# A change to a kernel

A Trainium2 kernel in raw Bass. Each change is traced through the code before it is run; then its result is given, and at the end why.

## The inputs

From the reference program:

~~~python
D_MODEL = 1024
BATCH = 1
SEQ = 256
DEPTH = 2
GRID_W = 64
CTX_LEN = 256
N_HEADS = 16
N_KV_HEADS = 4
HEAD_DIM = 64
GROUP = N_HEADS // N_KV_HEADS
ROPE_THETA = 10000.0
Q_BLOCK = 128
CONV_WIDTH = 3
SC_WIDTH = D_MODEL
DN_HEADS = 8
DN_DIM = 128
DN_CHUNK = 64
D_FF = 2816
N_BRANCH = 3
N_SUB = 3
EPS = 1e-6
ATT_Q = N_HEADS * HEAD_DIM
ATT_KV = N_KV_HEADS * HEAD_DIM
DN_W = DN_HEADS * DN_DIM
BRANCH_W = ATT_Q
SPLIT_SIZES = (ATT_Q, ATT_KV, ATT_KV, SC_WIDTH, SC_WIDTH, SC_WIDTH, 3 * DN_W, DN_W, DN_HEADS, DN_HEADS, DN_HEADS, DN_HEADS, N_BRANCH * D_MODEL)
D_IN_PROJ = ATT_Q + 2 * ATT_KV + 3 * SC_WIDTH + 4 * DN_W + 4 * DN_HEADS + N_BRANCH * D_MODEL
kernel_name = 'hybrid_dit_gqa_shortconv_gdn_macaron'
_drawn_inputs = setup_inputs
def setup_inputs(seed: int = 0) -> dict:
    key = jax.random.key(seed)
    ks = jax.random.split(key, 24)
    f32 = jnp.float32
    D = D_MODEL
    def nrm(k, shape, scale):
        return jax.random.normal(k, shape, f32) * scale
    dt = jnp.exp(jax.random.uniform(ks[17], (DEPTH, 2, DN_HEADS), f32, math.log(1e-3), math.log(1e-1)))
    return {
        'x': nrm(ks[0], (BATCH, SEQ, D), 1.0),
        'c': nrm(ks[1], (BATCH, D), 1.0),
        'ctx': nrm(ks[2], (BATCH, CTX_LEN, D), 1.0),
        'c_ctx': nrm(ks[3], (D,), 1.0),
        'w_ada': nrm(ks[4], (DEPTH, D, 3 * N_SUB * D), 0.5 * D ** -0.5),
        'b_ada': nrm(ks[5], (DEPTH, 3 * N_SUB * D), 0.02),
        'norm_g': 1.0 + nrm(ks[6], (DEPTH, N_SUB, D), 0.05),
        'ffn_w1': nrm(ks[7], (DEPTH, 2, D, D_FF), D ** -0.5),
        'ffn_w3': nrm(ks[8], (DEPTH, 2, D, D_FF), D ** -0.5),
        'ffn_w2': nrm(ks[9], (DEPTH, 2, D_FF, D), D_FF ** -0.5),
        'w_in': nrm(ks[10], (DEPTH, D, D_IN_PROJ), D ** -0.5),
        'b_in': nrm(ks[11], (DEPTH, D_IN_PROJ), 0.02),
        'q_norm_g': 1.0 + nrm(ks[12], (DEPTH, HEAD_DIM), 0.05),
        'k_norm_g': 1.0 + nrm(ks[13], (DEPTH, HEAD_DIM), 0.05),
        'sc_conv': nrm(ks[14], (DEPTH, CONV_WIDTH, SC_WIDTH), CONV_WIDTH ** -0.5),
        'dn_conv': nrm(ks[15], (DEPTH, CONV_WIDTH, 3 * DN_W), CONV_WIDTH ** -0.5),
        'dn_a_log': jnp.log(jax.random.uniform(ks[16], (DEPTH, 2, DN_HEADS), f32, 1.0, 16.0)),
        'dn_dt_bias': dt + jnp.log(-jnp.expm1(-dt)),
        'dn_norm_g': 1.0 + nrm(ks[18], (DEPTH, DN_DIM), 0.05),
        'w_br': nrm(ks[19], (DEPTH, N_BRANCH, BRANCH_W, D), BRANCH_W ** -0.5),
        'w_out': nrm(ks[20], (DEPTH, D, D), D ** -0.5),
        'final_norm_g': 1.0 + nrm(ks[21], (D,), 0.05),
    }
def setup_inputs(seed=0):
    import zlib
    import numpy as np
    out = dict(_drawn_inputs(seed))
    spreads = {}
    factors = {'ctx': 2.742, 'b_in': 4.514, 'q_norm_g': 8.0, 'k_norm_g': 8.0, 'dn_norm_g': 7.252}
    for name, (base, spread) in spreads.items():
        noise = np.random.default_rng([zlib.crc32(name.encode()), seed]).standard_normal(out[name].shape)
        drawn = base * np.exp(spread * noise) if base else spread * noise
        out[name] = __import__('jax').numpy.asarray(drawn.astype(out[name].dtype))
    for name, factor in factors.items():
        out[name] = (out[name] * factor).astype(out[name].dtype)
    return out
~~~

## The kernel

This version passes the check below. Parts that the changes do not touch are left out, as marked.

~~~python
from contextlib import ExitStack, contextmanager
import numpy as np
import concourse.bass as bass
from concourse import mybir
D = 1024
KT = D // 128
SEQ, CTX = 256, 256
T = CTX + SEQ
TC = T // 128
DEPTH = 2
HD = 64
NH, NKV = 16, 4
DNH = 8
# ... lines 14 to 23 left out
V_KV = 0
# ... lines 25 to 29 left out
CV = 6
# ... lines 31 to 41 stand in the diff
C_LV = 644
# ... lines 43 to 46 left out
NC = C_S4 + 32
R_AB, R_DT, R_AL = 0, 32, 48
# ... lines 49 to 55 stand in the diff
    def take(key, nblocks):
# ... lines 57 to 78 stand in the diff
                take(("br", l, 0), 3)
# ... lines 80 to 104 stand in the diff
    P = plan()
    NB = P["blocks"]
    ctx = ExitStack()
    with ctx:
        def sb(name, shape, dt=f32):
            return ctx.enter_context(nc.sbuf_tensor(name, shape, dt))
        def sem(name):
            return ctx.enter_context(nc.semaphore(name))
# ... lines 113 to 116 left out
        uh = sb("uh", [128, KT, T], f32r)
        ul = sb("ul", [128, KT, T], f32r)
        bh = sb("bh", [128, KT, T], f32r)
        bl = sb("bl", [128, KT, T], f32r)
        m = sb("m", [128, KT * T])
        cst = sb("cst", [128, NC])
        vec = sb("vec", [128, NV])
        rows = sb("row_vectors", [128, DEPTH, NR])
        kraw = sb("kraw", [128, T])
        idr = sb("idr", [128, 128], f32r)
        nidr = sb("nidr", [128, 128], f32r)
# ... lines 128 to 133 stand in the diff
        hv = sb("hv", [128, HV])
        hb = sb("hb", [128, HBN])
# ... lines 136 to 138 left out
        lmat = sb("lmat", [128, 2, 512])
        gcr = sb("gc_row", [128, 2, 512])
        XTf = sb("xtf", [128, 2, 512])
        gpre = sb("gate_pre", [128, 512])
        hgc = sb("hgc", [128, 8])
        bank = [ctx.enter_context(nc.psum_tensor(f"bank{i}", [128, 512], f32)) for i in range(8)]
# ... lines 145 to 148 left out
        def s_(a, n):
            return scr[:, a:a + n]
        nsq = s_(0, 1024).rearrange("p (a t) -> p a t", a=2)
        nvar, nrs = s_(1024, 512), s_(1536, 512)
        nacc = s_(2048, 512)
# ... lines 154 to 167 stand in the diff
        ktok = s_(3596, 512)
        vtok = s_(4108, 512)
# ... lines 170 to 202 left out
        pair_done = [sem("pair_done0"), sem("pair_done1")]
        consts_loaded, vecs_loaded, h_loaded, wab_loaded = (sem(n) for n in (
            "consts_loaded", "vecs_loaded", "h_loaded", "wab_loaded"))
        setup_act, setup_dve = sem("setup_act"), sem("setup_dve")
        ada_in = [sem(f"ada_in{k}") for k in range(2)]
# ... lines 208 to 214 stand in the diff
            "sq_ready", "sq_used", "var_ready", "rstd_ready", "ut_ready", "uh_ready", "u_ready"))
        sil_ready, hid_hi, hid_ready = sem("sil_ready"), sem("hid_hi"), sem("hid_ready")
        wab_reloaded, ab_acc, ab_flat = sem("wab_reloaded"), sem("ab_acc"), sem("ab_flat")
        ab_sum, ab_z, ab_exp, g_ready, gc_sum, gc_exp, tab_ready = (sem(n) for n in (
# ... lines 219 to 221 left out
        E = {n: sem(n) for n in (
            "hv_ready", "hb_ready", "hgc_ready", "pre_ready", "tap_ready", "conv_ready", "silu_ready", "hsq_ready",
            "l2_sum", "l2_var", "l2_rstd", "kn_ready", "qn_ready", "k_turned", "v_turned", "ktok_ready", "vtok_ready",
            "gram", "kq_sum", "kq_ready", "gs_ready", "dm_ready", "dt_ready", "eg_ready", "qt_ready", "it_ready",
            "at_ready", "atr_ready", "a_turned", "l_ready", "pm_ready", "q_sum", "qi_sum", "qtr_ready",
            "x_ready", "xt_ready", "lx_sum", "sm_ready", "xf_sum", "xf_ready",
# ... lines 228 to 230 left out
        A = {n: sem(n) for n in (
            "a_x", "a_sq", "a_sum", "a_var", "a_rstd", "a_norm", "a_swap", "a_done", "a_vx", "a_vturn", "a_vtok",
            "s_sum", "s_max", "s_exp", "s_scaled", "s_turned", "s_pt", "s_pv", "att_hi", "att_low")}
        C = {n: sem(n) for n in ("c_vec", "c_p4", "c_out", "c_hi", "c_ready", "br_gate", "mh_ready", "mx_ready")}
        out_ready, out_stored = sem("out_ready"), sem("out_stored")
        block = ctx.enter_context(nc.Block())
# ... lines 237 to 255 left out
        def have(eng, s, n):
            eng.wait_ge(s, n + 1)
        def conds(c0):
            return [(k, a, b) for k, a, b in ((0, 0, CTX), (1, CTX, T)) if a >= c0]
        def bc(ap, n, w):
            return ap.rearrange("p (a w) -> p a w", a=1).broadcast_to([128, n, w])
        def c4d(ap):
# ... lines 263 to 275 stand in the diff
                   (3, 0), (3, 1), (3, 2), (3, 3))
# ... lines 277 to 295 left out
        def _(sp):
            sp.dma_start(cst[:, 0:C_FIRST], consts_in[:, 0:C_FIRST]).then_inc(consts_loaded, 16)
            sp.dma_start(vec[:, :], vecs_in).then_inc(vecs_loaded, 16)
            def load(b, j):
                if isinstance(b, int) and b == 0:
                    sp.wait_ge(ada_used, 5 + j)
                sp.dma_start(raw[:, j:j + 1, :], stream[ds(4 * b + j, 1), :, :].rearrange("g p n -> p g n")).then_inc(raw_in[j], 16)
            def load_lead(n):
# ... lines 304 to 313 stand in the diff
            for j in range(4):
                load(0, j)
            sp.dma_start(cst[:, C_FIRST:NC], consts_in[:, C_FIRST:NC]).then_inc(tables_loaded, 16)
# ... lines 317 to 342 stand in the diff
                sp.dma_start(out.rearrange("(k p) t -> p k t", p=128)[:, t, :], m3[:, t, 0:SEQ]).then_inc(out_stored, 16)
            sp.wait_ge(out_stored, 16 * KT)
# ... lines 345 to 376 left out
        def _(act):
# ... lines 378 to 387 left out
            def rsqrt(out_, in_, ready):
                steps.do(act.activation(out_, in_, ACT.Ln))
                steps.sync()
                act.activation(out_, out_, ACT.Exp, scale=-0.5).then_inc(ready, 1)
            act.sem_inc(ada_row, 1)
            act.wait_ge(consts_loaded, 16)
            act.activation(idr[:, :], ident, ACT.Copy)
            act.activation(nidr[:, :], ident, ACT.Copy, scale=-1.0).then_inc(setup_act, 1)
# ... lines 396 to 405 stand in the diff
                    wait(act, sq_used, 2 * n)
# ... lines 407 to 457 left out
            def ffn(l, f):
                c0 = CTX if l == DEPTH - 1 and f == 1 else 0
                occ = 2 * l + f
                tile0 = occ * FT
                if f == 1 and l + 1 < DEPTH:
                    act.wait_ge(C["mx_ready"], 8 * (l + 1))
# ... lines 464 to 479 stand in the diff
                            split(B + 1, 2 * k + 1)
                            have(act, pair_done[k], G + 1)
                            act.activation(bh[:, ds(2 * i + k, 1), c0:T].rearrange("p a t -> p (a t)"), hbuf[:, k, c0:T],
                                           ACT.Copy).then_inc(hid_hi, 1)
# ... lines 484 to 491 left out
                        continue
# ... lines 493 to 498 stand in the diff
            def ab_rates(l):
# ... lines 500 to 588 left out
            def head(l, b, follow):
# ... lines 590 to 642 left out
                    gate_in(l, b)
# ... lines 644 to 650 stand in the diff
                prep_in(l, 0, 1)
                act.wait_ge(E["pre_ready"], 3 * l * DNH + 2)
                act.sem_inc(pair_done[0], 1)
# ... lines 654 to 694 left out
            def first_gates(l):
                B, _ = P[("gates", l)]
                c0 = CTX if l == DEPTH - 1 else 0
                for t in range(4):
                    act.wait_ge(panel_done, 4 * B + t + 1)
                    act.activation(kept[:, t, c0:T], bank[t][:, c0:T], ACT.Sigmoid,
                                   bias=vec[:, l * NVL + V_GZ + t:l * NVL + V_GZ + t + 1]).then_inc(C["br_gate"], 1)
                    if t % 2:
                        act.wait_ge(C["br_gate"], 24 * l + t + 1)
                        act.sem_inc(pair_done[t // 2], 1)
                    split(B + 1, t)
# ... lines 706 to 727 stand in the diff
# ... lines 728 to 787 left out
            def conv(l):
                B0, G0 = P[("conv", l)]
                c0 = CTX if l == DEPTH - 1 else 0
                with steps.loop(0, 2, 0) as i:
                    B = B0 + 3 * i
                    n0 = 8 * l + 4 * i
                    for t in range(4):
# ... lines 795 to 799 left out
                        act.activation(c4[:, c0:T], bank[q % 4][:, c0:T], ACT.Identity,
                                       bias=cvec[:, t * CV:t * CV + 1]).then_inc(C["c_p4"], 1)
# ... lines 802 to 804 left out
                        act.activation(bh[:, ds(4 * i + t, 1), c0:T].rearrange("p a t -> p (a t)"), cz[:, t % 2, c0:T],
                                       ACT.Copy).then_inc(C["c_hi"], 1)
            def project_out(l):
                B0, G0 = P[("out", l)]
# ... lines 809 to 814 stand in the diff
                    act.activation(uh[:, t, c0:T], m3[:, t, c0:T], ACT.Copy).then_inc(C["mh_ready"], 1)
                last_residual(B0, G0, 3 * l + 2)
            act.wait_ge(h_loaded, 16)
# ... lines 818 to 823 left out
            for l in range(DEPTH):
                if l:
                    norm(3 * l, l, 0)
# ... lines 827 to 832 stand in the diff
# ... lines 833 to 846 left out
        def _(dve):
            steps = Steps(dve, dve_step)
            stt = dve.scalar_tensor_tensor
            def split(B, j):
                if isinstance(B, int) and B >= NB:
# ... lines 852 to 879 stand in the diff
                    stt(out=normA[:, :, :], in0=mod[:, sc:sc + 8, :], scalar=1.0, in1=g, op0=ALU.add,
# ... lines 881 to 900 left out
            def first_sums():
                for t in range(1, KT - 1):
                    dve.wait_ge(sq_ready, t + 1)
                    wait(dve, sq_added, t - 1)
                    dve.tensor_tensor(nacc, nacc, nsq[:, t % 2, :], ALU.add).then_inc(sq_added, 1)
            def first_scaled():
                dve.wait_ge(rstd_ready, 1)
                for t in range(KT):
# ... lines 909 to 915 stand in the diff
                def affine(t):
                    dve.tensor_scalar(first_nut[:, t, CTX:T], first_nut[:, t, CTX:T], normA[:, t, 1:2], mod[:, t, 1:2],
                                      ALU.mult, ALU.add).then_inc(first_aff, 1)
# ... lines 919 to 927 left out
            def last_residual(B0, G0, n, c0):
                for i in range(2):
                    for j in range(4):
                        t = 4 * i + j
                        dve.wait_ge(panel_done, 4 * (B0 + i) + j + 1)
                        for k, a, b in conds(c0):
                            last = stt(out=h[:, t, a:b], in0=bank[j][:, a:b], scalar=hgate[:, t, k:k + 1],
                                       in1=h[:, t, a:b], op0=ALU.mult, op1=ALU.add)
                        last.then_inc(pair_done[j // 2] if j % 2 else res_ready, 1)
# ... lines 937 to 943 stand in the diff
                    for k, a, b in conds(c0):
                        t = t0 + j
                        hh = h[:, ds(t, 1), a:b].rearrange("p a t -> p (a t)")
                        last = stt(out=hh, in0=bank[j][:, a:b], scalar=hgate[:, ds(t, 1), k:k + 1].rearrange("p a t -> p (a t)"),
# ... lines 948 to 979 stand in the diff
                    B0, G0 = P[("down", l, f, p)]
                    have(dve, pair_done[1], G0)
                    if p == 0:
                        gates(l, 2 * f)
# ... lines 984 to 991 stand in the diff
            q3 = lambda a: q(a).rearrange("p (c n) -> p c n", c=TC)
            def ab_logits(l):
                row = lambda a, n: rows[:, l, a:a + n].rearrange("p (c n) -> p c n", c=1).broadcast_to([128, TC, n])
# ... lines 995 to 1207 left out
            def heads(l):
                B0 = P[("head", l)][0]
                if l == 0:
# ... lines 1211 to 1218 stand in the diff
                split(B0 + 1, 0)
# ... lines 1220 to 1236 left out
            def m_low(l, t):
                c0 = CTX if l == DEPTH - 1 else 0
                dve.wait_ge(C["mh_ready"], 8 * l + t + 1)
                dve.tensor_tensor(ul[:, t, c0:T], m3[:, t, c0:T], uh[:, t, c0:T].bitcast(f32), ALU.subtract).then_inc(C["mx_ready"], 1)
            def branch(l, r):
# ... lines 1242 to 1248 stand in the diff
                        split(B + 1, 2 * k)
                        if last and k:
                            for t in range(KT - 1):
                                m_low(l, t)
                        dve.wait_ge(panel_done, 4 * B + 2 * k + 2)
                        t0 = 2 * i + k + (2 if r == 0 else 0)
                        dve.wait_ge(C["br_gate"], n0 + t0 + 1)
                        mt = m3[:, ds(t0, 1), c0:T].rearrange("p a t -> p (a t)")
                        if r == 0:
                            dve.tensor_tensor(mt, sil[:, k, c0:T], bank[2 * k + 1][:, c0:T], ALU.mult).then_inc(pair_done[k], 1)
                        else:
                            steps.do(dve.tensor_tensor(hbuf[:, k, c0:T], sil[:, k, c0:T], bank[2 * k + 1][:, c0:T], ALU.mult))
# ... lines 1261 to 1272 stand in the diff
                            dve.tensor_copy(vt[:, j, :, :].rearrange("p c f -> p (c f)"),
# ... lines 1274 to 1399 left out
            def project_out(l):
# ... lines 1401 to 1404 left out
                last_residual(B0, G0, 3 * l + 2, c0)
# ... lines 1406 to 1417 stand in the diff
                else:
# ... lines 1419 to 1432 left out
        def _(pe):
            mm = pe.matmul
            def panel(B, j, xh, xl, c0, kts=KT, ready=None, lo=0, hi=None):
                hi = 3 * kts if hi is None else hi
                if lo == 0:
                    pe.wait_ge(lo_ready, 4 * B + j + 1)
                w = lambda t, a: a[:, j, 128 * t:128 * t + 128]
                for n in range(lo, hi):
                    t, r = n // 3, n % 3
                    if ready is not None and r == 0:
                        pe.wait_ge(ready[0], ready[1] + t + 1)
                    a, x = ((whi, xh), (whi, xl), (wlo, xh))[r]
                    last = mm(bank[j][:, c0:T], w(t, a), x[:, t, c0:T], start=n == 0, stop=n == 3 * kts - 1)
                if hi == 3 * kts:
                    last.then_inc(panel_done, 1)
# ... lines 1448 to 1479 stand in the diff
                wait(pe, var_ready, n)
                mm(bank[6][:, c0:T], ones, nacc[:, c0:T], start=True, stop=False).then_inc(sq_used, 1)
# ... lines 1482 to 1490 left out
            def last_products(B0, G0, n, xh, xl, c0, kts=KT, ready=None, tile=None):
                for i in range(2):
                    for j in range(4):
# ... lines 1494 to 1496 left out
                            continue
# ... lines 1498 to 1509 stand in the diff
                        pair_free(G, j)
                    panel(B, j, uh, ul, c0s[j], ready=(u_ready, 8 * n) if j == 0 else None, lo=3 * t, hi=3 * t + 3)
            def ffn(l, f, n):
                c0 = CTX if l == DEPTH - 1 and f == 1 else 0
# ... lines 1514 to 1543 stand in the diff
                        step(i, False)
# ... lines 1545 to 1739 left out
            def square_sum(l, b, n, at=0):
                a = (CTX if l == DEPTH - 1 else 0) if n else 0
                pe.wait_ge(E["hsq_ready"], 2 * (l * DNH + b) + n + 1)
                mm(bank[at + n][:, a:T], ones, hsq[:, n, a:T], start=True, stop=True).then_inc(E["l2_sum"], 1)
            def heads(l, n):
                B0, G0 = P[("head", l)]
# ... lines 1746 to 1752 stand in the diff
                    first_panels(B0, G0, c0s, n, [(t, 0), (t, 1)])
# ... lines 1754 to 1756 left out
# ... lines 1757 to 1770 stand in the diff
# ... lines 1771 to 1777 left out
# ... lines 1778 to 1800 stand in the diff
                        panel(B0, j, bh, bl, c0)
# ... lines 1802 to 1966 left out
def _panels(w):
    k, mm = w.shape
    p = w.reshape(k // 128, 128, mm // 128, 128).transpose(2, 1, 0, 3)
    if k < 1024:
        p = np.concatenate([p, np.zeros((p.shape[0], 128, 8 - k // 128, 128), np.float32)], 2)
# ... lines 1972 to 1988 stand in the diff
# ... lines 1989 to 2019 left out
def _fm(v):
    return v.reshape(-1, 128).T
def _vectors(c, c_ctx, b_ada, norm_g, b_in, q_norm_g, k_norm_g, sc_conv, dn_conv, dn_norm_g, final_norm_g):
    v = np.zeros((128, NV), np.float32)
    for l in range(DEPTH):
        L, b = l * NVL, b_in[l]
        def put(at, x):
            v[:, L + at:L + at + x.shape[1]] = x
# ... lines 2028 to 2037 left out
        for n in range(KT):
# ... lines 2039 to 2041 left out
            put(at + 3, sc_conv[l][:, 128 * n:128 * n + 128].T)
        for r, br in enumerate((2, 0, 1)):
# ... lines 2044 to 2050 stand in the diff
    return v
# ... lines 2052 to 2058 left out
def kernel(**inputs):
# ... lines 2060 to 2062 left out
    arrays = {
# ... lines 2064 to 2066 left out
                                          "dn_conv", "dn_norm_g", "final_norm_g"))),
# ... lines 2068 to 2073 stand in the diff
    out = nc.dram_tensor("out", (D, SEQ), mybir.dt.float32, kind="ExternalOutput").ap()
    gcd = nc.dram_tensor("gc_rows", (DEPTH * DNH, 1024), mybir.dt.float32, kind="Internal").ap()
# ... lines 2076 to 2078 left out
~~~

## The check

Each version is built for the chip and then run in the instruction-level simulator with its race detector on. The run must end, and the outputs must be finite and agree with the reference within bounds. A version can fail by a data race, a semaphore race, a deadlock, NaN or inf, wrong values, a read of memory that it has not written, or a refusal by the build. The simulator fills memory that was never written with NaN and refuses most reads of bytes that still belong to an earlier tile.

## Change 1, to the kernel above

~~~diff
--- before.py
+++ after.py
@@ -31,11 +31,11 @@
 V_GZ = V_CONV + KT * CV
 V_NG = V_GZ + 24
 V_DNG = V_NG + 24
-V_ADA = V_DNG + 1
-NVL = V_ADA + 72
+NVL = V_DNG + 1
 V_FG = 2 * NVL
 V_C = V_FG + KT
-NV = V_C + 2 * KT
+V_ADA = V_C + 2 * KT
+NV = V_ADA + 2 * 72
 C_ID, C_OFF, C_ONE, C_SEL = 0, 128, 256, 384
 C_FIRST = 388
 C_BLK, C_PERM = 388, 516
@@ -49,7 +49,7 @@
 NR = 64
 HB_G, HB_GC, HB_NEG, HB_BETA, HB_KD, HB_TOT = range(6)
 HBN = 48
-ADA_GROUPS = 18
+MODS = 72
 LEADS = 4
 def plan():
     at, blk = {}, 0
@@ -57,22 +57,26 @@
         nonlocal blk
         at[key] = (blk, blk)
         blk += nblocks
-    groups, steps = LEADS, []
-    def ride(key, n):
-        nonlocal groups
-        at[key] = (groups, n)
-        for i in range(n):
-            steps.append((groups + i, blk + i, i == 0 and key[-1] == 0))
-        groups += n
+    used = []
+    def tiles_in(key, first, n, per, places):
+        at[key] = len(used) - per * first
+        for i in range(first, n):
+            used.extend((blk + i + b, j) for b, j in places)
+    up_places = ((2, 1), (2, 2), (2, 3), (3, 0))
+    down_places = ((2, 2), (3, 0))
     for l in range(DEPTH):
         for f in range(2):
             for p, tiles in enumerate(PIECES):
                 n = tiles // 2
-                ride(("rides", l, f, p), n if (f == 0 or (l == 0 and p == 0)) else 0)
+                if (l, f) == (0, 1) and p == 0:
+                    at["second"] = len(used)
+                if (l, f) != (1, 1):
+                    tiles_in(("up_tiles", l, f, p), 1 if p == 0 else 0, n, 4, up_places)
                 take(("up", l, f, p), n)
+                if (l, f) == (0, 0) and p < 2:
+                    tiles_in(("down_tiles", p), 0, 2, 2, down_places)
                 take(("down", l, f, p), 2)
             if f == 0:
-                ride(("ada1", l, 0), 1)
                 take(("head", l), DNH)
                 take(("kv", l), 1)
                 take(("gates", l), 1)
@@ -80,25 +84,19 @@
                 take(("q", l), 2)
                 take(("br", l, 1), 4)
                 take(("conv", l), 6)
-                ride(("rides", l, "br"), 4 if l == 0 else 0)
                 take(("br", l, 2), 4)
                 take(("out", l), 2)
-    assert groups == DEPTH * ADA_GROUPS
+    assert len(used) == DEPTH * MODS - 4 * LEADS
     at["blocks"] = blk
     loads = {}
-    free = (0, 3)
-    for g, b, lead in steps:
-        if g == at[("rides", 0, "br")][0]:
-            free = (at[("br", 0, 1)][0], 0)
-        for k in range(2):
-            loads.setdefault(free, []).append(2 * g + k)
-            if lead:
-                free = (max(b + 1, 1), 2 + k)
-            else:
-                free = (b + 2, 2 * k)
+    for q in range(len(used)):
+        free = (0, 3) if q < 2 else used[q - 2]
+        if q - at["second"] in (0, 1):
+            free = (at[("conv", 0)][0] + 1, 0)
+        loads.setdefault(free, []).append(q)
     at["ada_loads"] = loads
     return at
-def build(nc, stream, h_in, vecs_in, rows_in, wab_in, consts_in, gcd, out):
+def build(nc, stream, h_in, vecs_in, rows_in, wab_in, consts_in, cond_in, gcd, out):
     f32, f32r = mybir.dt.float32, mybir.dt.float32r
     ALU, ACT, AX = mybir.AluOpType, mybir.ActivationFunctionType, mybir.AxisListType
     ds = bass.ds
@@ -128,6 +126,7 @@
         cstat = sb("cstat", [128, KT, 32])
         adaw = sb("ada_raw", [128, 2, 1024])
         mod = sb("mod", [128, DEPTH * 72, 2])
+        msum = sb("mod_sum", [128, 2, 2])
         normA = sb("normA", [128, KT, 2])
         hgate = sb("hgate", [128, KT, 2])
         tab = sb("tab", [128, DNH, HBN])
@@ -154,14 +153,15 @@
         nut = m[:, 1024:3072].rearrange("p (a t) -> p a t", a=4)
         sil = s_(3072, 1024).rearrange("p (a t) -> p a t", a=2)
         hbuf = s_(4096, 1024).rearrange("p (a t) -> p a t", a=2)
-        arow, arow_mixer = s_(5120, 256), m[:, 3072:3328]
+        arow = s_(5120, 256)
         SM = m[:, 2048:3072]
         abT = m[:, 1536:2048]
         first_nut = m[:, :].rearrange("p (a t) -> p a t", a=KT)
         flat = lambda x: x[:, :, :].rearrange("p d t -> p (d t)")
         lead_slots = [*(m[:, 1024 * k:1024 * k + 1024] for k in range(4)), *(raw[:, j, :] for j in range(4)), adaw[:, 0, :], adaw[:, 1, :],
                       flat(lmat), flat(gcr), flat(XTf), s_(2560, 1024), s_(3584, 1024), adaw[:, 0, :]]
-        ada_slots = [adaw[:, 0, :], adaw[:, 1, :]]
+        cond = (flat(lmat), flat(gcr))
+        product = (flat(XTf), s_(5120, 1024))
         pre = s_(0, 3 * 516).rearrange("p (j s t) -> p j s t", j=3, s=2)
         qkv = s_(1548, 1536).rearrange("p (j t) -> p j t", j=3)
         gate = s_(3084, 512)
@@ -208,7 +208,7 @@
         lead_in = [sem(f"lead_in{n}") for n in range(4 * LEADS)]
         tables_loaded, first_aff = sem("tables_loaded"), sem("first_aff")
         ada_used = sem("ada_used")
-        ada_row, ada_turned, mod_ready = (sem(n) for n in ("ada_row", "ada_turned", "mod_ready"))
+        ada_row, ada_turned, mod_sums = (sem(n) for n in ("ada_row", "ada_turned", "mod_sums"))
         res_ready, norm_gain, aff_ready = sem("res_ready"), sem("norm_gain"), sem("aff_ready")
         sq_added = sem("sq_added")
         sq_ready, sq_used, var_ready, rstd_ready, ut_ready, uh_ready, u_ready = (sem(n) for n in (
@@ -263,13 +263,6 @@
             return ap.rearrange("p (c t) -> p c t", c=TC)
         def norm_conds(n):
             return CTX if n >= 3 * DEPTH - 1 else 0
-        def lead(l, j):
-            if j == 1:
-                return P[("ada1", l, 0)][0]
-            g0, rides = P[("rides", l, j // 2, 0)]
-            return g0 if rides else None
-        def lead_after(n):
-            return lead(n // 3, n % 3) if n < 3 * DEPTH else None
         FIRST = ([(t, j) for j0 in (0, 2) for t in range(4) for j in (j0, j0 + 1)],
                  [(t, j) for t in range(4, KT) for j in (0, 1)], [(t, 2) for t in range(4, KT)], [(t, 3) for t in range(4, KT)])
         OPENING = ((0, 0), (0, 1), (1, 0), (1, 1), (0, 2), (1, 2), (2, 0), (2, 1), (2, 2), (0, 3), (1, 3), (2, 3),
@@ -304,10 +297,9 @@
                 if n == 4 * LEADS - 1:
                     sp.wait_ge(ada_used, 9)
                 sp.dma_start(lead_slots[n], stream[4 * NB + n, :, :]).then_inc(lead_in[n], 16)
-            def load_ada(q):
-                for s in range(2):
-                    sp.wait_ge(ada_used, (4 * LEADS, 10)[s] if isinstance(q, int) and q == 2 * LEADS else 2 * q + s - 1)
-                    sp.dma_start(adaw[:, s:s + 1, :], stream[ds(4 * NB + 2 * q + s, 1), :, :].rearrange("g p n -> p g n")).then_inc(ada_in[s], 16)
+            def load_ada(q, s):
+                sp.wait_ge(ada_used, 4 * LEADS + (0 if isinstance(q, int) and q < 2 else q - 1))
+                sp.dma_start(adaw[:, s:s + 1, :], stream[ds(4 * NB + 4 * LEADS + q, 1), :, :].rearrange("g p n -> p g n")).then_inc(ada_in[s], 16)
             sp.dma_start(h[:, :, :], h_in.rearrange("(k p) t -> p k t", p=128)).then_inc(h_loaded, 16)
             for n in range(4 * LEADS):
                 load_lead(n)
@@ -317,26 +309,28 @@
             sp.dma_start(rows[:, :, :].rearrange("p l n -> p (l n)"), rows_in).then_inc(wab_loaded, 16)
             after = P["ada_loads"]
             for q in after[(0, 3)]:
-                load_ada(q)
+                load_ada(q, q % 2)
             def pattern(b):
                 return [(j, q) for j in range(4) for q in after.get((b, j), [])]
+            def moved(pat, by):
+                return [(j, q + by) for j, q in pat]
             def block(b, todo):
                 for j in range(4):
                     sp.wait_ge(lo_ready, 4 * (b - 1) + j + 1)
                     load(b, j)
-                    for at, q in todo:
+                    for at, q, s in todo:
                         if at == j:
-                            load_ada(q)
+                            load_ada(q, s)
             b = 1
             while b < NB:
-                n = 1
-                while b + n < NB and pattern(b + n) == [(j, q + 2 * n) for j, q in pattern(b)]:
+                pat, n = pattern(b), 1
+                while b + n < NB and pattern(b + n) == moved(pat, len(pat) * n):
                     n += 1
                 if n == 1:
-                    block(b, pattern(b))
+                    block(b, [(j, q, q % 2) for j, q in pat])
                 else:
                     with sp.Fori(b, b + n) as i:
-                        block(i, [(j, q + 2 * (i - b)) for j, q in pattern(b)])
+                        block(i, [(j, q + len(pat) * (i - b), q % 2) for j, q in pat])
                 b += n
             for t in range(KT):
                 sp.wait_ge(out_ready, t + 1)
@@ -396,10 +390,10 @@
             act.wait_ge(vecs_loaded, 16)
             act.wait_ge(setup_dve, 1)
             act.activation(cstat[:, :, 0:2], vec[:, V_C:V_C + 16].rearrange("p (k c) -> p k c", c=2), ACT.Silu).then_inc(setup_act, 1)
-            def ada_evac(g, row=arow):
+            def ada_evac(g):
                 act.wait_ge(ada_used, 4 * g + 4)
                 have(act, ada_turned, g)
-                act.activation(row, bank[4][:, 0:256], ACT.Copy).then_inc(ada_row, 1)
+                act.activation(arow, bank[4][:, 0:256], ACT.Copy).then_inc(ada_row, 1)
             def square(n, t):
                 c0 = norm_conds(n)
                 if t == 0:
@@ -464,16 +458,16 @@
                     act.dma_start(wab, wab_in[:, (l + 1) * KT * 32:(l + 2) * KT * 32]).then_inc(wab_reloaded, 16)
                 for p, tiles in enumerate(PIECES):
                     B0, G0 = P[("up", l, f, p)]
-                    g0, rides = P[("rides", l, f, p)]
                     act.wait_ge(panel_done, 4 * B0)
                     def step(i, first):
                         B, G, n0 = B0 + i, G0 + i, tile0 + 2 * i
-                        if rides and first:
-                            ada_evac(g0)
                         for k in range(2):
                             split(B + 1, 2 * k)
-                            if rides and k and not first:
-                                ada_evac(g0 + i)
+                            if first and k == 0 and occ < 2:
+                                act.wait_ge(h_loaded, 32 * (occ + 1) + 16)
+                                for n in range(2):
+                                    last = act.activation(cond[n], cond[n], ACT.Silu)
+                                last.then_inc(setup_act, 1)
                             act.wait_ge(panel_done, 4 * B + 2 * k + 1)
                             have(act, pair_done[k], G)
                             act.activation(sil[:, k, c0:T], bank[2 * k][:, c0:T], ACT.Silu).then_inc(sil_ready, 1)
@@ -493,6 +487,9 @@
                     with act.Fori(0, 2) as i:
                         for j in range(4):
                             split(B0 + i + 1, j)
+            def load_cond():
+                for n in range(2):
+                    act.dma_start(cond[n], cond_in[n:n + 1, :].broadcast_to([128, 1024])).then_inc(h_loaded, 16)
             def ab_rows(l):
                 act.wait_ge(ab_acc, l + 1)
                 act.activation(abT, bank[6][:, :], ACT.Copy).then_inc(ab_flat, 1)
@@ -644,7 +641,6 @@
                 output_and_front(l, b, True, follow)
             def heads(l):
                 B0 = P[("head", l)][0]
-                ada_evac(lead(l, 1), arow_mixer)
                 ab_rows(l)
                 prep_in(l, 0, 0)
                 prep_tap(l, 0, 0)
@@ -706,22 +702,15 @@
             def branch(l, r):
                 B0, G0 = P[("br", l, r)]
                 c0 = CTX if l == DEPTH - 1 else 0
-                g0, rides = P[("rides", l, "br")] if r == 2 else (0, 0)
                 def step(i):
                     B = B0 + i
                     for k in range(2):
                         split(B + 1, 2 * k)
-                        if rides and k:
-                            ada_evac(g0 + i)
                         act.wait_ge(panel_done, 4 * B + 2 * k + 1)
                         have(act, pair_done[k], G0 + i)
                         act.activation(sil[:, k, c0:T], bank[2 * k][:, c0:T], ACT.Sigmoid,
                                        bias=vec[:, ds(l * NVL + V_GZ + 8 * r + 2 * i + k + (2 if r == 0 else 0), 1)]).then_inc(C["br_gate"], 1)
                         split(B + 1, 2 * k + 1)
-                if rides:
-                    for i in range(4):
-                        step(i)
-                    return
                 if r == 0:
                     for k in range(2):
                         norm_k(l, k)
@@ -809,6 +798,8 @@
                 c0 = CTX if l == DEPTH - 1 else 0
                 act.wait_ge(panel_done, 4 * B0 - 1)
                 have(act, pair_done[1], G0 - 1)
+                if l == 0:
+                    load_cond()
                 for t in range(KT):
                     if t >= KT - 2:
                         have(act, pair_done[t % 2], G0)
@@ -827,6 +818,7 @@
                 else:
                     first_norm()
                     act.wait_ge(u_ready, KT)
+                    load_cond()
                     act.dma_start(wab, wab_in[:, 0:KT * 32]).then_inc(wab_loaded, 16)
                 ffn(l, 0)
                 norm_rstd(3 * l + 1)
@@ -852,28 +844,38 @@
                     return
                 dve.wait_ge(hi_ready, 4 * B + j + 1)
                 dve.tensor_tensor(wlo[:, j, :], raw[:, j, :], whi[:, j, :].bitcast(f32), ALU.subtract).then_inc(lo_ready, 1)
-            for s in (*pair_done, mod_ready, E["head_ready"], C["c_out"]):
+            for s in (*pair_done, mod_sums, E["head_ready"], C["c_out"]):
                 dve.sem_inc(s, 1)
             dve.memset(cstat[:, :, :], 0.0).then_inc(setup_dve, 1)
-            def ada_mod(g, l, local):
+            def ada_mod(g):
                 have(dve, ada_turned, g + 1)
-                b0 = l * NVL + V_ADA + 4 * local
-                bias = vec[:, ds(b0, 4)].rearrange("p (a b) -> p a b", b=1).broadcast_to([128, 4, 2])
-                dve.tensor_tensor(mod[:, ds(4 * g, 4), :], bank[5][:, 0:8].rearrange("p (a b) -> p a b", b=2), bias,
-                                  ALU.add).then_inc(mod_ready, 1)
+                bias = vec[:, V_ADA + 4 * g:V_ADA + 4 * g + 4].rearrange("p (a b) -> p a b", b=1).broadcast_to([128, 4, 2])
+                dve.tensor_tensor(mod[:, 4 * g:4 * g + 4, :], bank[5][:, 0:8].rearrange("p (a b) -> p a b", b=2), bias,
+                                  ALU.add).then_inc(mod_sums, 1)
+            def modulation(q, s):
+                dve.wait_ge(ada_in[s], 8 * (q - s) + 16)
+                t = 4 * LEADS + q
+                for k in range(2):
+                    last = stt(out=product[k], in0=adaw[:, s, :], scalar=1.0, in1=cond[k], op0=ALU.mult, op1=ALU.mult, accum_out=msum[:, s, k:k + 1])
+                last.then_inc(mod_sums, 1)
+                dve.wait_ge(mod_sums, LEADS + q + 2)
+                dve.tensor_tensor(mod[:, ds(t, 1), :].rearrange("p a n -> p (a n)"), msum[:, s, :],
+                                  vec[:, ds(V_ADA + t, 1)].broadcast_to([128, 2]), ALU.add).then_inc(ada_used, 1)
+            def mods_ready(n):
+                dve.wait_ge(ada_used, n)
             def norm_var(n):
                 c0 = norm_conds(n)
                 dve.wait_ge(sq_used, 2 * n + 2)
                 dve.tensor_scalar(nvar[:, c0:T], bank[6][:, c0:T], 1.0 / D, EPS, ALU.mult, ALU.add).then_inc(var_ready, 1)
             def gates(l, j):
-                have(dve, mod_ready, ADA_GROUPS * l + 6 * (j + 1))
+                mods_ready(MODS * l + 24 * (j + 1))
                 gt = modc(l, 3 * j + 2)
                 steps.do(dve.tensor_scalar(hgate[:, :, :], mod[:, gt:gt + 8, :], 1.0 if j == 1 else 0.5, None, ALU.mult))
                 steps.sync()
             def norm(n, l, j):
                 c0 = norm_conds(n)
                 if j is not None:
-                    have(dve, mod_ready, ADA_GROUPS * l + 6 * j + 4)
+                    mods_ready(MODS * l + 24 * j + 16)
                     sc = modc(l, 3 * j + 1)
                     g = vec[:, l * NVL + V_NG + 8 * j:l * NVL + V_NG + 8 * j + 8]
                     g = g.rearrange("p (a b) -> p a b", b=1).broadcast_to([128, KT, 2])
@@ -909,7 +911,7 @@
                     dve.tensor_tensor(first_nut[:, t, :], h[:, t, :], nrs, ALU.mult).then_inc(ut_ready, 1)
             def first_norm():
                 g = vec[:, V_NG:V_NG + 8].rearrange("p (a b) -> p a b", b=1).broadcast_to([128, KT, 2])
-                have(dve, mod_ready, LEADS)
+                have(dve, mod_sums, LEADS)
                 stt(out=normA[:, :, :], in0=mod[:, 8:16, :], scalar=1.0, in1=g, op0=ALU.add, op1=ALU.mult).then_inc(norm_gain, 1)
                 dve.wait_ge(norm_gain, 1)
                 dve.wait_ge(ut_ready, KT)
@@ -937,7 +939,7 @@
                         if (i, j) == (1, 3):
                             norm_var(n)
                         split(B0 + i + 1, j)
-            def residual(B, G, t0, c0):
+            def residual(B, G, t0, c0, q=None):
                 for j in range(4):
                     split(B + 1, j)
                     dve.wait_ge(panel_done, 4 * B + j + 1)
@@ -948,32 +950,36 @@
                                    in1=hh, op0=ALU.mult, op1=ALU.add)
                     if j % 2:
                         last.then_inc(pair_done[j // 2], 1)
+                        if q is not None:
+                            modulation(q + j // 2, j // 2)
             def ffn(l, f):
                 c0 = CTX if l == DEPTH - 1 and f == 1 else 0
                 tile0 = (2 * l + f) * FT
                 for p, tiles in enumerate(PIECES):
                     B0, G0 = P[("up", l, f, p)]
-                    g0, rides = P[("rides", l, f, p)]
+                    q0 = P.get(("up_tiles", l, f, p))
                     dve.wait_ge(panel_done, 4 * B0)
                     def step(i, first):
                         B, G, n0 = B0 + i, G0 + i, tile0 + 2 * i
                         for k in range(2):
                             split(B + 1, 2 * k)
-                            if rides and first and k == 0:
-                                ada_mod(g0 + i, g0 // ADA_GROUPS, (g0 % ADA_GROUPS) + i)
                             dve.wait_ge(sil_ready, n0 + k + 1)
                             dve.wait_ge(panel_done, 4 * B + 2 * k + 2)
                             dve.tensor_tensor(hbuf[:, k, c0:T], sil[:, k, c0:T], bank[2 * k + 1][:, c0:T],
                                               ALU.mult).then_inc(pair_done[k], 1)
+                            if q0 is not None and not first:
+                                modulation(q0 + 4 * i + 2 * k, 0)
                             split(B + 1, 2 * k + 1)
                             dve.wait_ge(hid_hi, n0 + k + 1)
                             dve.tensor_tensor(bl[:, ds(2 * i + k, 1), c0:T].rearrange("p a t -> p (a t)"), hbuf[:, k, c0:T],
                                               bh[:, ds(2 * i + k, 1), c0:T].rearrange("p a t -> p (a t)").bitcast(f32),
                                               ALU.subtract).then_inc(hid_ready, 1)
-                        if rides and not first:
-                            ada_mod(g0 + i, g0 // ADA_GROUPS, (g0 % ADA_GROUPS) + i)
+                            if q0 is not None and not first:
+                                modulation(q0 + 4 * i + 2 * k + 1, 1)
                     if p == 0:
                         step(0, True)
+                        if q0 is not None:
+                            dve.wait_ge(setup_act, min(2 * l + f, 1) + 3)
                     with dve.Fori(1 if p == 0 else 0, tiles // 2) as i:
                         step(i, False)
                     tile0 += tiles
@@ -984,8 +990,9 @@
                     if p == len(PIECES) - 1:
                         last_residual(B0, G0, 3 * l + 1 + 2 * f, c0)
                     else:
+                        q0 = P[("down_tiles", p)] if (l, f) == (0, 0) else None
                         with dve.Fori(0, 2) as i:
-                            residual(B0 + i, G0 + i, 4 * i, c0)
+                            residual(B0 + i, G0 + i, 4 * i, c0, None if q0 is None else q0 + 2 * i)
                     have(dve, pair_done[0], G0 + 2)
                     have(dve, pair_done[1], G0 + 2)
             q = lambda a: SM[:, a:a + 64]
@@ -1211,8 +1218,6 @@
                     dve.wait_ge(tables_loaded, 16)
                 prep_vec(l, 0)
                 ab_logits(l)
-                g = lead(l, 1)
-                ada_mod(g, l, g - ADA_GROUPS * l)
                 prep_conv(l, 0, 0)
                 ab_gates(l)
                 prep_conv(l, 0, 1)
@@ -1242,7 +1247,6 @@
                 B0, G0 = P[("br", l, r)]
                 c0 = CTX if l == DEPTH - 1 else 0
                 n0 = (3 * l + r) * 8
-                g0, rides = P[("rides", l, "br")] if r == 2 else (0, 0)
                 def step(i, last=False):
                     B = B0 + i
                     for k in range(2):
@@ -1261,12 +1265,7 @@
                             steps.sync()
                             dve.tensor_tensor(mt, mt, hbuf[:, k, c0:T], ALU.add).then_inc(pair_done[k], 1)
                         split(B + 1, 2 * k + 1)
-                    if rides:
-                        ada_mod(g0 + i, (g0 + i) // ADA_GROUPS, (g0 + i) % ADA_GROUPS)
-                if rides:
-                    for i in range(4):
-                        step(i, i == 3)
-                else:
+                if True:
                     if r == 0:
                         for j in range(2):
                             dve.wait_ge(A["a_vturn"], 2 * l + j + 1)
@@ -1406,12 +1405,12 @@
                 have(dve, pair_done[0], G0 + 2)
                 have(dve, pair_done[1], G0 + 2)
             first_sums()
-            ada_mod(0, 0, 0)
+            ada_mod(0)
             norm_var(0)
-            ada_mod(1, 0, 1)
+            ada_mod(1)
             first_scaled()
             for g in range(2, LEADS):
-                ada_mod(g, 0, g)
+                ada_mod(g)
             for l in range(DEPTH):
                 if l:
                     norm(3 * l, l, 0)
@@ -1448,32 +1447,24 @@
             def pair_free(G, j):
                 if j % 2 == 0:
                     have(pe, pair_done[j // 2], G)
-            def ada_pair(g, k):
-                for s in range(2):
-                    j = 2 * k + s
+            def ada_first(g):
+                for j in range(4):
                     if j == 0:
                         have(pe, ada_row, g)
-                    if isinstance(g, int) and g < LEADS:
-                        pe.wait_ge(lead_in[4 * g + j], 16)
-                        w = lead_slots[4 * g + j]
-                    else:
-                        pe.wait_ge(ada_in[s], 16 * (2 * (g - LEADS) + k + 1))
-                        w = ada_slots[s]
+                    pe.wait_ge(lead_in[4 * g + j], 16)
+                    w = lead_slots[4 * g + j]
                     for kk in range(2):
                         for half in range(2):
                             at = 32 * (2 * kk + half)
                             last = mm(bank[4][at:at + 32, 0:256], cstat[:, 2 * j + kk, :], w[:, 512 * kk + 256 * half:512 * kk + 256 * half + 256],
                                       start=j == 0, stop=j == 3)
                     last.then_inc(ada_used, 1)
-            def ada_turn(g, row=arow):
+            def ada_turn(g):
                 have(pe, ada_row, g + 1)
-                have(pe, mod_ready, g)
+                have(pe, mod_sums, g)
                 for t in range(2):
-                    last = mm(bank[5][:, 4 * t:4 * t + 4], row[:, 128 * t:128 * t + 128], cst[:, C_SEL:C_SEL + 4], start=True, stop=True)
+                    last = mm(bank[5][:, 4 * t:4 * t + 4], arow[:, 128 * t:128 * t + 128], cst[:, C_SEL:C_SEL + 4], start=True, stop=True)
                 last.then_inc(ada_turned, 1)
-            def ada_first(g):
-                ada_pair(g, 0)
-                ada_pair(g, 1)
             def sums_but_last(n):
                 c0 = norm_conds(n)
                 pe.wait_ge(sq_added, 6 * n + 6)
@@ -1498,12 +1489,7 @@
                         pair_free(G0 + i, j)
                         panel(B0 + i, j, xh, xl, c0, kts=kts, ready=ready if (i, j) == (0, 0) else None)
                 sums_but_last(n)
-                after = lead_after(n)
-                if after is not None:
-                    ada_pair(after, 0)
                 sum_last(n)
-                if after is not None:
-                    ada_pair(after, 1)
             def first_panels(B, G, c0s, n, order):
                 for t, j in order:
                     if t == 0:
@@ -1514,30 +1500,18 @@
                 tile0 = (2 * l + f) * FT
                 for p, tiles in enumerate(PIECES):
                     B0, G0 = P[("up", l, f, p)]
-                    g0, rides = P[("rides", l, f, p)]
                     def step(i, first):
                         B, G = B0 + i, G0 + i
                         if first and n == 0:
-                            first_panels(B, G, (0,) * 4, 0, OPENING)
-                            ada_pair(g0, 0)
-                            first_panels(B, G, (0,) * 4, 0, FIRST[1] + FIRST[2])
-                            ada_pair(g0, 1)
-                            first_panels(B, G, (0,) * 4, 0, FIRST[3])
-                            ada_turn(g0)
+                            first_panels(B, G, (0,) * 4, 0, list(OPENING) + FIRST[1] + FIRST[2] + FIRST[3])
                             return
                         if first:
                             for order in FIRST:
                                 first_panels(B, G, (c0,) * 4, n, order)
-                            if rides:
-                                ada_turn(g0 + i)
                             return
                         for j in range(4):
                             pair_free(G, j)
                             panel(B, j, uh, ul, c0)
-                            if rides and j % 2 == 0:
-                                ada_pair(g0 + i, j // 2)
-                        if rides:
-                            ada_turn(g0 + i)
                     if p == 0:
                         step(0, True)
                     with pe.Fori(1 if p == 0 else 0, tiles // 2) as i:
@@ -1746,7 +1720,6 @@
                 c0 = CTX if l == DEPTH - 1 else 0
                 if l == 0:
                     pe.wait_ge(tables_loaded, 16)
-                g = lead(l, 1)
                 c0s = (c0, 0, 0, c0)
                 done = 0
                 for t in range(KT):
@@ -1757,14 +1730,12 @@
                 pair_free(G0, 2)
                 panel(B0, 2, uh, ul, c0s[2], hi=6)
                 ab_turn(l)
-                ada_turn(g, arow_mixer)
                 panel(B0, 2, uh, ul, c0s[2], lo=6)
                 ab_sums(l)
                 panel(B0, 3, uh, ul, c0s[3], hi=12)
                 pe.wait_ge(gct_ready, l + 1)
                 pe.transpose(bank[7][0:64, 256:384], SM[:, 896:960], ident).then_inc(gct_turned, 1)
                 panel(B0, 3, uh, ul, c0s[3], lo=12)
-                have(pe, mod_ready, g + 1)
                 project = projections(l, 0, 96, True)
                 project(12)
                 square_sum(l, 0, 0, 4)
@@ -1778,23 +1749,9 @@
             def branch(l, r, ready):
                 B0, G0 = P[("br", l, r)]
                 c0 = CTX if l == DEPTH - 1 else 0
-                g0, rides = P[("rides", l, "br")] if r == 2 else (0, 0)
                 if r == 0:
                     for s, n in ready:
                         have(pe, s, n)
-                if rides:
-                    for i in range(4):
-                        for j in range(4):
-                            if (i, j) == (0, 1):
-                                for s, n in ready:
-                                    have(pe, s, n)
-                            if (r, i, j) != (1, 0, 0):
-                                pair_free(G0 + i, j)
-                                panel(B0 + i, j, *((uh, ul) if j % 2 == 0 else (bh, bl)), c0)
-                            if j % 2 == 0:
-                                ada_pair(g0 + i, j // 2)
-                        ada_turn(g0 + i)
-                    return
                 if r == 0:
                     for j in range(4):
                         pair_free(G0, j)
@@ -1972,17 +1929,19 @@
     return p.reshape(-1, 128, 1024)
 def _stream(w_ada, ffn_w1, ffn_w3, ffn_w2, w_in, w_br, w_out):
     P = plan()
-    s = np.zeros((4 * P["blocks"] + 4 * DEPTH * ADA_GROUPS, 128, 1024), np.float32)
+    s = np.zeros((4 * P["blocks"] + DEPTH * MODS, 128, 1024), np.float32)
     def put(key, panels):
         b = P[key][0]
         s[4 * b:4 * b + len(panels)] = panels
-    def ada(g):
-        l, n = g // ADA_GROUPS, g % ADA_GROUPS
-        w = w_ada[l][:, 512 * n:512 * n + 512].reshape(1024, 2, 2, 128).transpose(0, 2, 1, 3)
+    def lead(g):
+        w = w_ada[0][:, 512 * g:512 * g + 512].reshape(1024, 2, 2, 128).transpose(0, 2, 1, 3)
         return w.reshape(4, 2, 128, 512).transpose(0, 2, 1, 3).reshape(4, 128, 1024)
-    for g in range(DEPTH * ADA_GROUPS):
-        at = 4 * (P["blocks"] + g)
-        s[at:at + 4] = ada(g)
+    at = 4 * P["blocks"]
+    for g in range(LEADS):
+        s[at + 4 * g:at + 4 * g + 4] = lead(g)
+    for n in range(4 * LEADS, DEPTH * MODS):
+        l, t = n // MODS, n % MODS
+        s[at + n] = w_ada[l][:, 128 * t:128 * t + 128].T
     qo = _q_order()
     for l in range(DEPTH):
         wi = w_in[l]
@@ -2044,7 +2003,7 @@
             put(V_GZ + 8 * r, _fm(b[OGZ + 1024 * br:OGZ + 1024 * br + 1024]))
         put(V_NG, _fm(norm_g[l].reshape(-1)))
         put(V_DNG, dn_norm_g[l][:, None])
-        put(V_ADA, _fm(b_ada[l]))
+        v[:, V_ADA + MODS * l:V_ADA + MODS * l + MODS] = _fm(b_ada[l])
     v[:, V_FG:V_FG + KT] = _fm(final_norm_g)
     v[:, V_C:V_C + 2 * KT:2] = _fm(c_ctx)
     v[:, V_C + 1:V_C + 2 * KT:2] = _fm(c[0])
@@ -2068,6 +2027,7 @@
         "rows": _rows(a["b_in"], a["dn_dt_bias"], a["dn_a_log"]),
         "wab": np.ascontiguousarray(a["w_in"][:, :, OAB:OAB + 32].reshape(DEPTH, KT, 128, 32).transpose(2, 0, 1, 3)).reshape(128, -1),
         "consts": _tables(),
+        "cond": np.ascontiguousarray(np.concatenate([a["c_ctx"].reshape(1, -1), a["c"].reshape(1, -1)])),
     }
     nc = bacc.Bacc("TRN2", target_bir_lowering=False, num_devices=1, dynamic_dma_scratch_size=1024)
     aps = [nc.dram_tensor(k, v.shape, mybir.dt.float32, kind="ExternalInput").ap() for k, v in arrays.items()]
~~~

### Trace

1. The diff by hunk.
 - Layout: `V_ADA` moves behind `V_C`, `MODS = 72`.
 - `plan`: group rides become per-tile places in `used`. `build` gains `cond_in`.
 - Buffers: `msum`; `cond` over `lmat`/`gcr`; `product` over `XTf` and `s_(5120, 1024)`; `arow_mixer` goes.
 - `mod_ready` becomes `mod_sums`; `lead`, `lead_after` go.
 - SP: `load_ada(q, s)` loads one tile into `adaw[:, s]`; the loop merger uses `len(pat)`.
 - ACT: later `ada_evac` calls go; `load_cond` and a Silu on `cond` arrive.
 - DVE: `modulation`, `mods_ready`; calls in ffn steps and `residual`.
 - PE: `ada_pair` and all rides go; banks 4 and 5 keep the four lead groups.
 - Host: `_stream`, `_vectors`, `cond` array.

2. Vector layout. Old width is 2·NVL+24 with 72 ADA columns in each NVL; the new one moves the same 144 columns to the end, so `NV` is unchanged. The host writes `v[:, V_ADA + MODS * l:...]` and DVE reads `V_ADA + t`, t running 0..143. `_fm(b_ada[l])` has 9216/128 = 72 columns. These agree.

3. Does the tile count close? FT = 2816/128 = 22, so the pieces hold 11 up steps. Each counted ffn skips the first: 10·4 = 40. Three ffns give 120; `down_tiles` for p<2 of (0,0) add 2·2·2 = 8. 128 = 2·72−16 meets the assert. `bh` holds 8 tiles, so at least three pieces are needed; 8, 8, 6 is taken below for hand runs (`PIECES` is not printed).

4. SP against DVE, first trips. Step B=1 handles q=0..3. q=0,1 load at (0,3) after `ada_used` ≥ 16, when all leads are read, lead 15 in `adaw[:, 0]` included. q=2 loads at (3,1), behind `lo_ready` for split(2,1) and `ada_used` ≥ 17. DVE does split(2,0), tile 0, split(2,1), tile 1, split(2,2), tile 2. Tile 0 precedes split(2,1), so SP gets through before tile 2 is needed. q=3 at (3,2) waits for split(2,2), which precedes tile 3. q=5, at (4,0), waits split(3,0), the first action of step B=2. No cycle.

5. Middle trip across up and down. Up tiles 8..11 at B=3, down tiles 12..15 at B=4,5. q=12 frees at (5,3), behind split(4,3), done in step 3. q=13 at (6,0) waits split(5,0), the first action of down B=4. q=14 at (6,2) waits split(5,2), also in B=4. q=15 at (7,0) waits split(6,0), the first of B=5, and its own use follows split(6,3). q=16 at (7,2), q=17 at (8,0) come before up B=6's first and second tiles. Last step of piece 2, B=14: q=45,46,47 load at (16,0),(16,1),(16,2), each behind a split that precedes its tile. Closed.

6. Could the merged SP loop freeze a wrong slot? `q % 2` is taken once, so the pattern length must be even when n>1. Block 3 has 3 loads, followed by a 4-load block, no merge. Blocks 4–5 have 4; 6–7 have [(0,13),(2,14)], [(0,15),(2,16)], length 2; 8–11 have 4; 12–13 have 2; 14–15 have 4; 16 has 3 and stands alone. Only even ones merge; empty ones carry nothing.

7. The second group: q=48,49 are put at `(at[("conv", 0)][0] + 1, 0)`. They wait for 63 and 64 on `ada_used`; ffn(0,0) ends with 16+48 = 64. For (1,0), q=88,89 free from tiles 86,87 at most three blocks on, before they are used. Fine.

8. Semaphore numbers. `ada_in[s]` ≥ 8·(q−s)+16: q=0→16, q=2→32, q=1→16, q=3→32. Starts stay even (0, 12, 16, ...), so s matches parity. Each slot has one DMA in flight, since q waits for tile q−2; thus the full 16 is meaningful, as the Trainium skill's page on DMA asks. `mod_sums` starts at 1, leads make it 5, tile q makes it q+6 = `LEADS + q + 2`. `ada_used` after tile q is 17+q. PE gives its first 16 and DVE adds only behind `ada_turned`, so the two sources are ordered.

9. Are modulations there before use? gates(0,0) needs 24: 16+12 = 28. norm j=1 needs 40, gates 48, norm j=2 needs 64: exactly 64 present. gates(0,2) at the first down of ffn(0,1) needs 72: 64+12 = 76. Layer 1's first norm needs 88: 104. gates 96, then 112 with 144 done. None hangs.

10. `cond` life. ACT issues the two loads after `u_ready` KT; lead slots 10, 11 in `lmat`, `gcr` were read by PE before `ada_turned`, which DVE awaited before `first_norm`. `h_loaded` goes 16, 48, 80; the waits are 32·1+16 and 32·2+16, both full totals, so partial counts cannot satisfy them. Silu raises `setup_act` to 3, then 4; DVE waits `min(2l+f,1)+3`. Layer 1's first ffn reuses the second load, with no mixer in between. The reload in `project_out(0)` follows `panel_done` of the last branch, past the heads. Any alias of these buffers in left-out lines is unseen.

11. `product[1]` at scr 5120..6144: `arow` ends its life with the leads, and `hbuf` ends at 5120. Does it hit `wab`, loaded during ffn? The reload waits for `mx_ready` and the first load for `u_ready`, which points to `m`; its declaration and the size of `scr` are left out.

12. Same-engine reads: the Trainium skill's VectorE page says DRAIN does not make read-after-write safe without a semaphore. `msum` is read after `dve.wait_ge(mod_sums, LEADS + q + 2)`, raised by the second reduction; VectorE is a strict FIFO, so the first is behind it. `mod` is read after `mods_ready`, and in `first_norm` after `have(dve, mod_sums, LEADS)`. Operands are all SBUF fp32, starting at partition 0.

13. Values: `stream[at+n]` is W[:,128t:128t+128] transposed, so partition is output channel; times silu(c) summed gives that channel. Order c_ctx, c matches `V_C` even/odd. `cond` is last among `arrays` as in the signature; the call itself is unseen.

14. Removed waits: `have(pe, mod_ready, g + 1)` guarded bank 5 against `ada_mod`; now its last read precedes `u_ready`, which PE awaits. Branch 2 takes the general path, which layer 1 already took with no rides. The PE `OPENING` concatenation keeps the panel order.

15. Forecast: a pass. The riskiest access is DVE reading `adaw` while SP refills it, closed by the `ada_used` wait of `4 * LEADS + q - 1`. The remaining doubt is unseen aliases and the extent of `scr`.

Verdict before the run: it passes the check (chance of passing: 82 in 100).

### Result

The version passed the check. It also gave the right result on a Trainium2 chip.

## Why change 1 passed

A near version failed with a data race:

~~~text
RaceCondition: Single-core race (core 0)
WRITE(xtf) without proper synchronization with prior op WRITE(xtf) which is DVE instruction #52, but this WRITE is only synchronized with DVE instructions through #47.
Prior Instruction I-5946 : DVE TensorScalarPtr wait:S[ada_in0]>=R[DVE_tmp_5943] out=[dt.float32@xtf_set:[[1024, 128], [1, 1024]], dt.float32@mod_sum_set:[[4, 128], [1, 1]]] in=[dt.float32@ada_raw_set:[[2048, 128], [1, 1024]], 1, dt.float32@lmat_set:[[1024, 128], [1, 1024]]] op0=AluOpType.mult reverse0=False op1=AluOpType.mult reverse1=False apply_transpose=False is_tensor_scalar_addr=False is_scalar_tensor_tensor=True is_tensor_tensor_scan=False negate_second_output=False 
[cut]
~~~

From that version to this one:

~~~diff
--- before.py
+++ after.py
@@ -162,5 +162,5 @@
                       flat(lmat), flat(gcr), flat(XTf), s_(2560, 1024), s_(3584, 1024), adaw[:, 0, :]]
         cond = (flat(lmat), flat(gcr))
-        product = flat(XTf)
+        product = (flat(XTf), s_(5120, 1024))
         pre = s_(0, 3 * 516).rearrange("p (j s t) -> p j s t", j=3, s=2)
         qkv = s_(1548, 1536).rearrange("p (j t) -> p j t", j=3)
@@ -857,5 +857,5 @@
                 t = 4 * LEADS + q
                 for k in range(2):
-                    last = stt(out=product, in0=adaw[:, s, :], scalar=1.0, in1=cond[k], op0=ALU.mult, op1=ALU.mult, accum_out=msum[:, s, k:k + 1])
+                    last = stt(out=product[k], in0=adaw[:, s, :], scalar=1.0, in1=cond[k], op0=ALU.mult, op1=ALU.mult, accum_out=msum[:, s, k:k + 1])
                 last.then_inc(mod_sums, 1)
                 dve.wait_ge(mod_sums, LEADS + q + 2)
~~~

The easiest place to break is the scratch output of the two reductions in `modulation`. They issue back to back on DVE with no wait between them, and nothing reads what they put in `product`; only `msum` is used. `product = (flat(XTf), s_(5120, 1024))` with `out=product[k]` sends them to separate bytes.

The near version had `product = flat(XTf)`, so both wrote the same 1024 columns. Its message names I-5946 as the prior write of `xtf`. That write takes `ada_raw` and `lmat` (`cond[0]`) and puts its sum in one column of `mod_sum`, so it is the k=0 reduction. The later write is cut off; it is likely the k=1 one, ordered only through #47 while the prior write is #52.

Between tiles, `dve.wait_ge(mod_sums, LEADS + q + 2)` stands before the next tile's first write. The k=1 reduction raises that count, and the Trainium skill's PSUM page calls the VectorE queue strict FIFO, so k=0 is covered too.

The deciding rule comes from the message: two VectorE instructions that write the same bytes need a wait or an explicit drain between them. The VectorE page supports it only for read-after-write.

The trace in hindsight. The forecast was right. The counts recompute: 3·40+8 = 128 tiles, `ada_in` thresholds 16, 16, 32, 32, `mod_sums` at q+6, `h_loaded` at 48 and 80, `ada_used` at 64 after the first ffn.

The trace is incomplete at the place that mattered. Step 12 tests reads of `msum` and `mod`, and step 11 looks for other owners of `product[1]`; neither asks whether the two adjacent reductions write the same bytes. Step 15 picks the `adaw` refill as riskiest instead.

Step 3 assumed pieces of 8, 8, 6. Steps 10, 11 and 13 rested on left-out lines: other aliases, the extent of `scr`, the declaration of `wab`, the build call. The pass settles these for the check, and the chip gave the right result.

To carry over. When a change adds back-to-back VectorE reductions whose full-size output is thrown away, check that adjacent ones write different scratch bytes and that a wait stands before each buffer is written again; the race detector counts write-after-write even if nobody reads the bytes.
